# A change to a kernel

A Trainium2 kernel in raw Bass. Each change is traced through the code before it is run; then its result is given, and at the end why.

## The inputs

From the reference program:

~~~python
D_MODEL = 1024
BATCH = 1
SEQ = 256
DEPTH = 2
EPS = 1e-6
GRID_W = 64
D_MIX = D_MODEL
HEAD_DIM = 64
ATT_HEADS = (D_MIX // 2) // HEAD_DIM
ATT_KV_HEADS = 2
ATT_GROUP = ATT_HEADS // ATT_KV_HEADS
ATT_WIDTH = ATT_HEADS * HEAD_DIM
KV_WIDTH = ATT_KV_HEADS * HEAD_DIM
ATT_SCALE = HEAD_DIM ** -0.5
Q_BLOCK = 128
ROPE_THETA = 10000.0
ROPE_AXIS_DIM = HEAD_DIM // 2
HGRN_WIDTH = D_MIX // 4
HGRN_DK = 64
HGRN_DV = 64
HGRN_HEADS = HGRN_WIDTH // HGRN_DV
HGRN_CHUNK = 16
CONV_WIDTH = D_MIX - ATT_WIDTH - HGRN_WIDTH
CONV_KERNEL = 31
CONV_PAD = (CONV_KERNEL - 1) // 2
D_FF = 4 * D_MODEL
IN_COLS = ATT_WIDTH + 2 * KV_WIDTH + 5 * HGRN_WIDTH + 2 * CONV_WIDTH
N_A_LAYERS = DEPTH // 2
N_B_LAYERS = DEPTH - N_A_LAYERS
DN_ALPHA = (2.0 * DEPTH) ** 0.25
DN_BETA = (8.0 * DEPTH) ** -0.25
LN_EPS = 1e-5
HEAD_NORM_EPS = 1e-6
MIX_WIDTH = D_MODEL
MEM_LEN = 256
MEM_HEADS = 4
MEM_HEAD_DIM = D_MODEL // 16
MEM_WIDTH = MEM_HEADS * MEM_HEAD_DIM
GLA_HEADS = 4
GLA_GATE_RANK = 16
def setup_inputs(seed=0):
    out = dict(first_inputs(seed))
    for name, value in second_inputs(seed + 1).items():
        if name != "x":
            out[name + "_2"] = value
    return out
def setup_inputs(seed=0):
    import zlib
    import numpy as np
    out = dict(_drawn_inputs(seed))
    spreads = {}
    factors = {'q_norm': 5.952,
     'k_norm': 6.797,
     'conv_ln_b': 4.442,
     'a_b_gate_2': 8.0,
     'a_norm_g_2': 21.918}
    for name, (base, spread) in spreads.items():
        noise = np.random.default_rng([zlib.crc32(name.encode()), seed]).standard_normal(out[name].shape)
        drawn = base * np.exp(spread * noise) if base else spread * noise
        out[name] = jnp.asarray(drawn.astype(out[name].dtype))
    for name, factor in factors.items():
        out[name] = (out[name] * factor).astype(out[name].dtype)
    return out
~~~

## The kernel

This version passes the check below. Parts that the changes do not touch are left out, as marked.

~~~python
from contextlib import ExitStack
import numpy as np
import concourse.bass as bass
from concourse import mybir
F32 = mybir.dt.float32
BF16 = mybir.dt.bfloat16
F32R = mybir.dt.float32r
I32 = mybir.dt.int32
U32 = mybir.dt.uint32
ALU = mybir.AluOpType
ACT = mybir.ActivationFunctionType
AX = mybir.AxisListType
P = 128
TOK = 256
TT = TOK // P
D = 1024
KT = D // P
DEPTH = 2
HP = 2048
SLOTS = 4
# ... lines 21 to 32 left out
MEM_H = 4
SLOT_H = 6
# ... lines 35 to 42 left out
PAIRS = KEYS // 2
# ... lines 44 to 58 left out
N_IN, N_OUT, N_UP, N_DOWN = 10, 4, 16, 16
N_FIRST = [N_IN + N_OUT + 1 + N_UP + N_DOWN + (1 if l == 0 else 0) for l in range(DEPTH)]
N_MIX2, N_WQ, N_DENSE, N_SHARED = [11, 10], 8, 2 * PAIRS, 6
# ... lines 62 to 65 left out
HP_SECOND = [sum(N_FIRST), HP_SHARED + N_SHARED]
# ... lines 67 to 93 left out
    def mark(self, ins, s=None, n=1):
        s = self.own if s is None else s
        self.count[s.name] = self.count.get(s.name, 0) + n
        ins.then_inc(s, n)
        return self.count[s.name]
    def step(self, ins, s=None):
        s = self.own if s is None else s
        self.eng.wait_ge(s, self.mark(ins, s))
def build(nc, stream, x_in, mem_in, const_in, par_in, lb_in, par2_in, wg2_in, mask_in, lev_in, rows_in, sk_in, out):
    ctx = ExitStack()
    with ctx:
        sems = {}
        def sem(name):
            if name not in sems:
                sems[name] = ctx.enter_context(nc.semaphore(name))
            return sems[name]
# ... lines 110 to 119 left out
        HI = [at(f"hi{i}", [P, HP], F32R) for i in range(SLOTS)]
        LO = [at(f"lo{i}", [P, HP], F32R) for i in range(SLOTS)]
        XH = at("xh", [P, KT, TOK], F32R)
        XL = at("xl", [P, KT, TOK], F32R)
# ... lines 124 to 177 left out
        def flat(t):
            return t.rearrange("p a b -> p (a b)")
# ... lines 180 to 183 left out
        MIX2 = at("mix2", [P, KT, TOK])
# ... lines 185 to 268 left out
        PS = [ctx.enter_context(nc.psum_tensor(f"lin{i}", [P, 512], F32)) for i in range(4)]
        M = [ctx.enter_context(nc.psum_tensor(f"m{i}", [P, 512], F32)) for i in range(4)]
# ... lines 271 to 274 left out
        raw_loaded = [sem(f"raw_loaded{i}") for i in range(SLOTS)]
        bank_free = [sem(f"bank_free{i}") for i in range(4)]
        hi_ready, lo_ready, hp_used = sem("hi_ready"), sem("lo_ready"), sem("hp_used")
# ... lines 278 to 283 left out
        def reads_before(i):
            return sum(read_out[j] for j in range(i % 4, i, 4))
        def evicted(eng, i, it=0):
            eng.wait_ge(bank_free[i % 4], reads_before(i) + 1 + it)
        block = ctx.enter_context(nc.Block())
        @block.sync
        def _(sp):
# ... lines 291 to 296 left out
            with sp.Fori(1, rounds) as g:
                for i in range(SLOTS):
                    sp.wait_ge(lo_ready, g * SLOTS + (i + 1 - SLOTS))
                    sp.dma_start(RAW[:, i, :], stream[g * SLOTS + i]).then_inc(raw_loaded[i], 16)
            for i in range(SLOTS * rounds, N_HP):
                sp.wait_ge(lo_ready, i + 1 - SLOTS)
                sp.dma_start(RAW[:, i % SLOTS, :], stream[i]).then_inc(raw_loaded[i % SLOTS], 16)
# ... lines 304 to 364 left out
        def _(act):
            a = Steps(act, sem("act_step"))
            nxt = [0]
            def hi(i, it=0):
                act.wait_ge(raw_loaded[i % SLOTS], 16 * (i // SLOTS + 1) + it * 16)
                if i >= SLOTS:
                    act.wait_ge(hp_used, i + 1 - SLOTS + it * SLOTS)
                act.activation(HI[i % SLOTS][:], RAW[:, i % SLOTS, :], ACT.Copy).then_inc(hi_ready, 1)
            def hi_to(n):
                while nxt[0] < min(n, N_HP):
                    hi(nxt[0])
                    nxt[0] += 1
# ... lines 377 to 401 left out
            def mem_evict(g):
                i = HP_MEM[g]
                act.wait_ge(hp_used, i + 1)
                act.activation(KVM[g][:], PS[i % 4][:], ACT.Copy).then_inc(bank_free[i % 4], 1)
# ... lines 406 to 408 left out
            for l in range(DEPTH):
# ... lines 410 to 417 left out
                else:
                    hi_to(h0 + 3)
                    act.wait_ge(hp_used, h0)
# ... lines 421 to 435 left out
                for u in range(N_IN):
                    hi_to(h0 + u + 4)
                    i = h0 + u
                    act.wait_ge(hp_used, i + 1)
# ... lines 440 to 451 left out
                    ins.then_inc(bank_free[i % 4], 1)
# ... lines 453 to 474 left out
                def conv_silu(n):
                    if n == 4:
                        act.wait_ge(sem("cvar_done"), l + 1)
                        rstd(XX[:, 1, 0:256], PS[1][:, 256:512], 256, EPS, sem("crs_ready"))
# ... lines 479 to 482 left out
                    elif n == 6:
                        act.wait_ge(sem("mix_ready"), l + 1)
                        a.mark(act.activation(flat(XH[:, 4:8, :]), flat(MIXF[:, 4:8, :]), ACT.Copy), sem("mixh_ready"))
                eight_heads_act(act, a, l, more_diags, conv_silu)
                a.step(act.activation(flat(XH[:, 0:4, :]), flat(MIXF[:, 0:4, :]), ACT.Copy), sem("mixh_ready"))
# ... lines 488 to 496 left out
                hi_to(h1 + 2)
                xh_evict(1 + 2 * l, lambda k: par(l, "norm_mlp", k))
                mem_evict(2 * l)
                hi_to(h1 + 3)
                with act.Fori(0, N_UP // 4) as it:
                    for u in range(4):
                        hi(h1 + u + 3, it)
                        act.wait_ge(hp_used, h1 + u + 1 + it * 4)
                        act.wait_ge(sem("hid_ready"), 16 * l + u + 1 + it * 4)
                        act.activation(RB[:, u % 2, :], PS[(h1 + u) % 4][:], ACT.Relu).then_inc(bank_free[(h1 + u) % 4], 1)
# ... lines 507 to 510 left out
                hi_to(h1 + N_UP + N_DOWN + 2)
            for l in range(DEPTH):
                s0 = HP_SECOND[l]
                act.wait_ge(sem("x_ready"), 2 * l + 1)
                act.wait_ge(hp_used, HP_SHARED if l > 0 else s0)
# ... lines 516 to 518 left out
                hi_to(HP_SHARED + 2 if l > 0 else s0 + 3)
                xh_evict(4 + 2 * l)
                if l > 0:
                    for u in range(N_SHARED):
                        hi_to(HP_SHARED + u + 4)
                        i = HP_SHARED + u
                        act.wait_ge(hp_used, i + 1)
                        b = PS[i % 4]
# ... lines 527 to 530 left out
                        ins.then_inc(bank_free[i % 4], 1)
                def mixing_panel(u):
                    hi_to(s0 + u + 4)
                    i = s0 + u
                    act.wait_ge(hp_used, i + 1)
                    b = PS[i % 4]
                    if l == 0 and u >= 5:
                        t, j = (GV, u - 5) if u < 8 else (GR, u - 8)
                        ins = act.activation(t[:, :, 256 * j:256 * j + 256], b[:].rearrange("p (t n) -> p t n", t=2), ACT.Copy)
                    else:
                        t = (QM if u == 4 else GQ[:, 2 * u:2 * u + 2, :] if u < 2 else GK[:, 2 * u - 4:2 * u - 2, :]) if l == 0 \
                            else QM if u == 0 else QD[:, 2 * u - 2:2 * u, :]
                        ins = act.activation(flat(t[:] if t is QM else t), b[:], ACT.Copy)
                    ins.then_inc(bank_free[i % 4], 1)
                k96 = slice(0, GLA_K)
                if l == 0:
                    for u in range(4):
                        mixing_panel(u)
# ... lines 549 to 555 left out
                    mixing_panel(4)
# ... lines 557 to 561 left out
                    mixing_panel(5)
                else:
                    mixing_panel(0)
                p0 = 6 if l == 0 else 1
                attention_act(act, a, 16 + 4 * l, MEM_H, HEAD ** -0.5, lambda n: MIX2[64 * (n % 2):64 * (n % 2) + 64, 6 + n // 2, :],
                              lambda n: 64 * (n % 2), PM2, PT2,
                              panel=lambda n: mixing_panel(p0 + n))
                p1 = p0 + MEM_H + 1
                def mix_high(a0, a1):
                    a.mark(act.activation(flat(XH[:, a0:a1, :]), flat(MIX2[:, a0:a1, :]), ACT.Copy), sem(f"mix_high{l}"))
                if l == 0:
                    mix_high(6, 8)
                    hi_to(s0 + N_MIX2[l] + 3)
# ... lines 575 to 589 left out
                            a.step(ins)
                    rstd(SMALL[:, 48:56], SMALL[:, 48:56], GLA_V, EPS, sem("grs_ready"))
                    act.wait_ge(sem("got_done"), 1)
                    for kt in range(6):
                        ins = act.activation(XH[:, kt, :], M[kt // 2][:, 256 * (kt % 2):256 * (kt % 2) + 256], ACT.Copy, scale=P2[:, 4 + kt:5 + kt])
# ... lines 595 to 621 stand in the diff
                rstd(SMALL[:, 60:62], SMALL[:, 56:60].rearrange("p (t k) -> p t k", k=2)[:, :, 1], 1, LN_EPS, sem("ln_rstd"))
                def head_scores(h):
                    act.wait_ge(sem("keysc_done"), PH * l + h + 1)
                    a.mark(act.activation(SC[:, :, 2 * h:2 * h + 2, :], M[h % 4][:].rearrange("p (t s k) -> p t s k", t=TT, s=2), ACT.Copy), sem("keysc_ready"))
                act.wait_ge(sem("x_ready"), 2 * l + 2)
                act.dma_start(x_scr, X[:]).then_inc(sem("x_spilled"), 16)
                act.dma_start(SK[:], sk_in[l]).then_inc(sem("keys_loaded"), 16)
                hi_to(w0 + 3)
# ... lines 630 to 632 left out
                for u in range(N_WQ):
                    hi_to(w0 + u + 4)
                    i = w0 + u
                    act.wait_ge(hp_used, i + 1)
                    act.activation(flat(QP[:, 2 * u:2 * u + 2, :]), PS[i % 4][:], ACT.Copy).then_inc(bank_free[i % 4], 1)
# ... lines 638 to 642 left out
                def gelu(s):
                    act.wait_ge(hp_used, d0 + u_at(s) + 1)
                    if s >= AHEAD:
                        act.wait_ge(sem("al_ready"), s00 + s - AHEAD + 1)
                    elif s == TABLE_END:
                        for i in range(2):
                            act.wait_ge(sem(f"table_stored{i}"), 16 * (STORES // 2) * (l + 1))
                    act.activation(H[:, s % AHEAD, :], PS[s % 4][:], ACT.Gelu).then_inc(sem("ge_ready"), 1)
                def act_high(s):
                    act.wait_ge(sem("a_ready"), s00 + s + 1)
                    if s >= 2:
                        act.wait_ge(hp_used, d0 + v_at(s - 2) + 1)
# ... lines 655 to 667 left out
                for s in range(AHEAD):
                    hi_to(d0 + s + 4)
                    for c in range(2):
                        for k in units_at(s, KT * c, KT * c + KT):
# ... lines 672 to 702 left out
                hi_to(d0 + N_DENSE + 2)
                act.wait_ge(sem("ln_var"), 2 * l + 2)
                rstd(SMALL[:, 60:62], SMALL[:, 56:60].rearrange("p (t k) -> p t k", k=2)[:, :, 1], 1, LN_EPS, sem("ln_rstd"))
        def eight_heads_dve(dve, v, l, between):
# ... lines 707 to 748 left out
        def _(dve):
            v = Steps(dve, sem("dve_step"))
            nxt = [0]
            def lo(i, it=0):
                dve.wait_ge(hi_ready, i + 1 + it * 4)
                dve.tensor_tensor(LO[i % SLOTS][:], RAW[:, i % SLOTS, :], HI[i % SLOTS][:].bitcast(F32), ALU.subtract).then_inc(lo_ready, 1)
            def lo_to(n):
                while nxt[0] < min(n, N_HP):
                    lo(nxt[0])
                    nxt[0] += 1
# ... lines 759 to 774 left out
            def residual(h):
                for u in range(4):
# ... lines 777 to 779 left out
                    dve.wait_ge(hp_used, h + 3 + n)
                    xv = X[:, tt, 512 * n:512 * n + 512]
                    dve.tensor_tensor(xv, xv, PS[(h + u) % 4][:], ALU.add).then_inc(bank_free[(h + u) % 4], 1)
# ... lines 783 to 787 left out
            v.step(dve.tensor_tensor(LBS[:, 4:8], LBS[:, 4:8], LBS[:, 8:12], ALU.subtract), sem("lb_shifted"))
# ... lines 789 to 800 left out
            for l in range(DEPTH):
# ... lines 802 to 885 left out
                def mix_low(a, b, n):
                    dve.wait_ge(sem("mixh_ready"), n)
                    v.step(dve.tensor_tensor(flat(XL[:, a:b, :]), flat(MIXF[:, a:b, :]), flat(XH[:, a:b, :].bitcast(F32)), ALU.subtract), sem("mixl_ready"))
                def other_outputs(n):
# ... lines 890 to 897 left out
                    elif n == 2:
                        dve.wait_ge(sem("diag_used"), 2 * CONV_K * (l + 1))
                        for ct in range(2):
                            c = slice(256 * ct, 256 * ct + 256)
                            v.step(dve.tensor_scalar(AC[:, c], PS[1][:, c], par(l, "cb", ct), None, ALU.add), sem("cy0_ready"))
# ... lines 903 to 919 left out
                    elif n == 6:
                        dve.wait_ge(sem("ceg_ready"), l + 1)
                        v.step(dve.tensor_tensor(flat(MIXF[:, 6:8, :]), AC[:], EG[:], ALU.mult), sem("mix_ready"))
                    elif n == 7:
                        mix_low(4, 8, 2 * l + 1)
                lo_to(h0 + N_IN + N_OUT)
                eight_heads_dve(dve, v, l, other_outputs)
                mix_low(0, 4, 2 * l + 2)
                if l == 0:
                    for kp in range(4):
                        dve.wait_ge(sem("memh_ready"), kp + 1)
                        m = slice(2 * kp, 2 * kp + 2)
                        v.mark(dve.tensor_tensor(flat(MEML[:, m, :]), M[kp][:], flat(MEMH[:, m, :].bitcast(F32)), ALU.subtract), sem("meml_ready"))
                residual(h0 + N_IN)
                h1 = h0 + N_IN + N_OUT + 1
                norm_rows(XS2, 2 * l + 2)
                xl_evict(1 + 2 * l, lambda k: par(l, "norm_mlp", k))
                lo_to(h1 + 3)
                with dve.Fori(0, N_UP // 4) as it:
                    for u in range(4):
                        lo(h1 + u + 3, it)
                        dve.wait_ge(bank_free[(h1 + u) % 4], reads_before(h1 + u) + 1 + it)
# ... lines 942 to 945 left out
                        dve.tensor_tensor(flat(HL[:, at_, :]), SQ[:], flat(HH[:, at_, :].bitcast(F32)), ALU.subtract)\
# ... lines 947 to 952 left out
                lo_to(h1 + N_UP + N_DOWN + 2)
                residual(h1 + N_UP + N_DOWN - 4)
            STATS = SMALL[:, 64:112].rearrange("p (t c k) -> p t c k", t=TT, k=6)
            def layer_norm(n, chunks):
# ... lines 957 to 959 left out
                for tt in range(TT):
                    ins = dve.scalar_tensor_tensor(out=X[:, tt, :], in0=X[:, tt, :], scalar=SMALL[:, 56 + 2 * tt:57 + 2 * tt], in1=ROWS[:, 0, :],
                                                   op0=ALU.subtract, op1=ALU.mult)
# ... lines 963 to 984 left out
            for l in range(DEPTH):
                s0 = HP_SECOND[l]
                xl_evict(4 + 2 * l)
                lo_to(HP_SHARED + 2 if l > 0 else s0 + 3)
                if l == 0:
                    lo_to(s0 + 7)
# ... lines 991 to 997 left out
                    v.step(dve.tensor_tensor(flat(LG[k96]), flat(LG[k96]), flat(EXA[k96]), ALU.subtract))
                    v.step(dve.tensor_tensor_scan(flat(B[k96]), flat(SM[k96]), flat(LG[k96]), 0.0, ALU.mult, ALU.add))
                    bc = B[k96].rearrange("p h (n c) -> p (h n) c", c=GLA_C)
                    v.step(dve.tensor_tensor(KE[k96].rearrange("p h (n c) -> p (h n) c", c=GLA_C),
                                             bc[:, :, GLA_C - 1].unsqueeze(2).to_broadcast([GLA_K, 16, GLA_C]), bc, ALU.subtract), sem("cum_ready"))
                    lo_to(s0 + 8)
                    dve.wait_ge(sem("gexp_ready"), 1)
                    v.mark(dve.tensor_tensor(flat(KE[k96]), flat(KE[k96]), flat(GK[k96]), ALU.mult))
                    v.mark(dve.tensor_tensor(flat(KTD[k96]), flat(EXB[k96]), flat(GK[k96]), ALU.mult))
                    v.step(dve.scalar_tensor_tensor(out=flat(QTD[k96]), in0=flat(GQ[k96]), scalar=GLA_K ** -0.5, in1=flat(EXA[k96]),
                                                    op0=ALU.mult, op1=ALU.mult), sem("gqk_ready"))
                p0 = s0 + (6 if l == 0 else 1)
                lo_to(p0 + 3)
# ... lines 1011 to 1017 stand in the diff
                    dve.wait_ge(sem("gatt_done"), 1)
                    cm = cst("causal").unsqueeze(1).to_broadcast([P, 8, GLA_C])
                    v.step(dve.scalar_tensor_tensor(out=ATT[:], in0=cm, scalar=3.0e38, in1=M[0][:].rearrange("p (a c) -> p a c", c=GLA_C),
                                                    op0=ALU.mult, op1=ALU.min))
# ... lines 1022 to 1041 left out
                else:
# ... lines 1043 to 1052 left out
                    def slot_sum(n):
# ... lines 1054 to 1056 left out
                        c = 49 + 2 * (n % 2)
                        o = PD[:, (n // 2) % 2, n % 2, :]
                        v.mark(dve.reciprocal(SMALL[:, 53:54], SMALL[:, c:c + 1]))
                        v.step(dve.tensor_tensor(S3[:, n % 2, 0:256], S3[:, n % 2, 0:256], S3[:, n % 2, 256:512], ALU.add))
                        v.step(dve.tensor_tensor(S3[:, n % 2, 0:256], S3[:, n % 2, 0:256], S3[:, n % 2, 512:768], ALU.add))
# ... lines 1062 to 1073 stand in the diff
                        if kt % 2 == 0:
                            dve.wait_ge(sem("mix_high0"), kt // 2 + 2)
# ... lines 1076 to 1084 stand in the diff
                lo_to(w0)
                for u in range(4):
                    i = s0 + N_MIX2[l] + u
                    n, tt = divmod(u, 2)
                    if u >= 2:
                        lo_to(w0 + u - 1)
                    dve.wait_ge(hp_used, s0 + N_MIX2[l] + 3 + n)
                    xv = X[:, tt, 512 * n:512 * n + 512]
                    dve.scalar_tensor_tensor(out=xv, in0=xv, scalar=DN_ALPHA, in1=PS[i % 4][:], op0=ALU.mult, op1=ALU.add).then_inc(bank_free[i % 4], 1)
# ... lines 1094 to 1098 left out
                lo_to(w0 + 3)
# ... lines 1100 to 1118 left out
                v.step(dve.tensor_tensor(GX[:], BS[:], BS[:, :, 0:1].to_broadcast([P, TT * PH, TOPK]), ALU.subtract), sem("gx_shifted"))
                dve.wait_ge(lo_ready, d0 + POOL_LO)
                nxt[0] = d0 + POOL_LO
                lo_to(d0 + POOL_LO + 1)
# ... lines 1123 to 1128 left out
                v.mark(dve.tensor_tensor(BF[:, 3, :], BF[:, 3, :], BF[:, 1, :], ALU.subtract))
                v.step(dve.scalar_tensor_tensor(out=BF[:, 2, :], in0=BF[:, 2, :], scalar=FULL * TOPK / NARROW - FULL, in1=BF[:, 0, :],
                                                op0=ALU.subtract, op1=ALU.subtract))
                v.step(dve.tensor_tensor(BF[:, 2:4, :], BF[:, 2:4, :], WIDE[:].unsqueeze(1).to_broadcast([P, 2, TT * PH * TOPK]), ALU.mult))
                v.step(dve.tensor_tensor(JF[:].rearrange("p s g k -> p s (g k)"), BF[:, 0:2, :], BF[:, 2:4, :], ALU.add))
                lo_to(d0 + POOL_LO + 2)
                for side in range(2):
# ... lines 1136 to 1139 left out
                    lo_to(d0 + POOL_LO + (3 if side == 0 else 6))
# ... lines 1141 to 1143 left out
                    if side == 0:
                        lo_to(d0 + POOL_LO + 4)
# ... lines 1146 to 1150 left out
                lo_to(d0 + TABLE_AT + 1)
# ... lines 1152 to 1171 left out
                def act_low(s):
                    dve.wait_ge(sem("ah_ready"), s00 + s + 1)
                    dve.tensor_tensor(AL[s % 2][:], H[:, s % AHEAD, :], AH[s % 2][:].bitcast(F32), ALU.subtract).then_inc(sem("al_ready"), 1)
                for s in range(TABLE_AT, TABLE_END):
                    for k in units_at(s, 0, KT):
                        one_hots(k)
                    lo_to(d0 + s + 2)
                    for k in units_at(s, KT, 2 * KT):
                        one_hots(k)
                lo_to(d0 + AHEAD)
# ... lines 1182 to 1195 left out
                lo_to(d0 + N_DENSE + 2)
# ... lines 1197 to 1211 left out
        def _(pool):
# ... lines 1213 to 1222 left out
            for g in range(1, N_MEM):
                if g == 1:
                    pool.wait_ge(hp_used, HP_MEM[1] - 4)
                elif g == 2:
# ... lines 1227 to 1231 left out
            for l in range(DEPTH):
                d0 = HP_DENSE[l]
                w0, s00 = d0 - N_WQ, PAIRS * l
                pool.wait_ge(lo_ready, w0 + 3)
                for i in range(w0 + 3, d0 + POOL_LO):
                    pool.wait_ge(hi_ready, i + 1)
                    pool.tensor_tensor(LO[i % SLOTS][:], RAW[:, i % SLOTS, :], HI[i % SLOTS][:].bitcast(F32), ALU.subtract).then_inc(lo_ready, 1)
# ... lines 1239 to 1246 left out
        def _(pe):
            def warm(n, bank):
                for _ in range(n):
                    pe.matmul(bank[:, 0:256], cst("ident"), CST[:, 0:256], start=True, stop=True)
            def transposes(inst, src, ready, n=0, bank=M[0]):
                warm(n, bank)
# ... lines 1253 to 1259 left out
            def three(out_, ah, al, bh, bl, first, last, **kw):
                pe.matmul(out_, ah, bh, start=first, stop=False, **kw)
                pe.matmul(out_, ah, bl, start=False, stop=False, **kw)
                return pe.matmul(out_, al, bh, start=False, stop=last, **kw)
            def hp_wait(i, it=0, bank=True):
                pe.wait_ge(lo_ready, i + 1 + it * 4)
                if bank and reads_before(i) > 0:
                    pe.wait_ge(bank_free[i % 4], reads_before(i) + it)
            def half(i, modes, it=0, hh=XH, hl=XL, k0=0, first=True, last=True, between=lambda c: None, inst=None):
                hp_wait(i, it, first)
                def operand(start, k):
                    if inst is not None and start and k % 2 == 0:
                        pe.wait_ge(sem("xl_ready"), 4 * inst + k // 2 + 1)
                s, b = i % SLOTS, PS[i % 4]
                wh, wl = (t[s][:].rearrange("p (k n) -> p k n", k=KT) for t in (HI, LO))
                if modes == "rr":
                    for tt in range(TT):
                        for k in range(KT):
                            operand(tt == 0, k)
                            ins = three(b[:, 256 * tt:256 * tt + 256], hh[:, k0 + k, P * tt:P * tt + P], hl[:, k0 + k, P * tt:P * tt + P],
                                        wh[:, k, :], wl[:, k, :], first and k == 0 and (last or tt == 0), last and k == KT - 1, skip_group_check=not (first and last))
                else:
                    for c, mode in enumerate(modes):
                        if c == 1:
                            between(0)
                        n = slice(P * c, P * c + P)
                        if mode == "c":
                            for k in range(KT):
                                operand(c == 0, k)
                                ins = three(b[:, 256 * c:256 * c + 256], wh[:, k, n], wl[:, k, n], hh[:, k, :], hl[:, k, :], k == 0, k == KT - 1)
                        else:
                            for tt in range(TT):
                                for k in range(KT):
                                    ins = three(b[:, 256 * c + P * tt:256 * c + P * tt + P], hh[:, k, P * tt:P * tt + P], hl[:, k, P * tt:P * tt + P],
# ... lines 1294 to 1309 stand in the diff
                    g = g0 + n
                    if n >= 2:
                        pe.wait_ge(sem("exp_ready"), g - 1)
                    for qt in range(2):
                        ins = pe.matmul(M[g % 2][:, 256 * qt:256 * qt + 256], q(n)[:, P * qt:P * qt + P], k(n), start=True, stop=True)
# ... lines 1315 to 1338 left out
            def mem_panel(g):
                pe.wait_ge(*((sem("meml_ready"), 4) if g == 0 else (sem("memt_loaded"), 32 * g)))
                half(HP_MEM[g], "rr" if g % 2 else "cc", hh=MEMH, hl=MEML)
            for l in range(DEPTH):
# ... lines 1343 to 1346 left out
                def products(st):
# ... lines 1348 to 1352 left out
                    last = [None, None]
                    for d in range(2):
                        for ht in range(2):
                            for tt in range(TT):
                                for j in range(2):
                                    o, c = slice(64 * j, 64 * j + 64), 256 * ht
                                    to = M[j][:, 256 * d + P * ht:256 * d + P * ht + P]
                                    if 1 <= st <= LEVELS:
                                        m, t = 1 << (st - 1), slice(c + P * tt, c + P * tt + P)
                                        last[j] = pe.matmul(to[:, 64 * tt:64 * tt + 64].rearrange("p (b m) -> p b m", m=m), KS[o, d, t],
                                                            halves(QS[o, d, t], m)[:, :, 1 - d, :], start=True, stop=True)
                                    elif tt == 0:
                                        key, query = c + P * d, c + P * (d if st == 0 else 1 - d)
                                        kt, qt = (ACC[o, key:key + P], Q[o, query:query + P]) if st == 0 else                                             (KS[o, d, key:key + P], QS[o, d, query:query + P])
                                        last[j] = pe.matmul(to, kt, qt, start=True, stop=True)
                    for ins in last:
                        ins.then_inc(sem("hsc_done"), 1)
                def values(st):
                    pe.wait_ge(sem("hsm_ready"), 2 * (STEPS * l + st + 1))
                    last = [None, None]
                    for d in range(2):
                        for ht in range(2):
                            for tt in range(TT):
                                for j in range(2):
                                    o, c, h = slice(64 * j, 64 * j + 64), 256 * ht, 2 * ht + j
                                    sc = SS[:, st % 2, j, 256 * d + P * ht:256 * d + P * ht + P]
                                    if 1 <= st <= LEVELS:
                                        m = 1 << (st - 1)
                                        last[j] = pe.matmul(halves(M[3][o, c + P * tt:c + P * tt + P], m)[:, :, 1 - d, :], VR[:, tt, 64 * h:64 * h + 64],
                                                            sc[:, 64 * tt:64 * tt + 64].rearrange("p (b m) -> p b m", m=m),
                                                            start=False, stop=False, skip_group_check=True)
                                    elif tt == 0:
                                        query = c + P * (d if st == 0 else 1 - d)
                                        last[j] = pe.matmul(M[3][o, query:query + P], VR[:, d, 64 * h:64 * h + 64], sc, start=(st == 0 and d == 0 and ht == 0),
                                                            stop=(st > LEVELS), skip_group_check=True)
                    for ins in last:
# ... lines 1389 to 1480 left out
                for u in range(N_OUT):
# ... lines 1482 to 1491 left out
                    wide(h0 + N_IN + u, h0 + N_IN, u % 2, XH, XL, 4 - 4 * (u // 2), u < 2, u >= 2)
                h1 = h0 + N_IN + N_OUT + 1
                mem_panel(2 * l)
                transposes(1 + 2 * l, XS2, lambda: pe.wait_ge(sem("rows_ready"), 2 * l + 2), 2)
                with pe.Fori(0, N_UP // 4) as it:
                    for u in range(4):
                        half(h1 + u, "cc", it, inst=2 * l + 1 if u == 0 else None)
                h2 = h1 + N_UP
                for u in range(N_DOWN):
                    pe.wait_ge(sem("hid_ready"), 16 * l + 2 * (u // 2) + 4)
                    wide(h2 + u, h2, u % 2, HH, HL, 4 * (u // 2), u < 2, u >= N_DOWN - 2)
            k96 = slice(0, GLA_K)
            for l in range(DEPTH):
                s0 = HP_SECOND[l]
                transposes(4 + 2 * l, X, lambda: pe.wait_ge(sem("x_ready"), 2 * l + 1), 22 if l > 0 else 0, PS[3])
                warm(5, PS[3])
                if l > 0:
                    for u in range(N_SHARED):
                        half(HP_SHARED + u, "cc" if u < 3 else "rr", inst=6 if u == 0 else None)
                def mixing_panel(u):
                    half(s0 + u, "rr" if l == 0 and u >= 5 else "cc", inst=4 if l == 0 and u == 0 else None)
                if l == 0:
                    for u in range(4):
                        mixing_panel(u)
                    evicted(pe, s0)
# ... lines 1517 to 1521 left out
                    mixing_panel(4)
                    mixing_panel(5)
                    pe.wait_ge(sem("lsig_ready"), 1)
                else:
                    mixing_panel(0)
                    pe.wait_ge(sem("mix_loaded1"), 48)
                evicted(pe, s0 + (4 if l == 0 else 0))
                p0 = 6 if l == 0 else 1
                attention_pe(16 + 4 * l, MEM_H, lambda n: QM[64 * (n % 2):64 * (n % 2) + 64, n // 2, :],
                             lambda n: KVL[64 * (n % 2):64 * (n % 2) + 64, 256 * (n // 2):256 * (n // 2) + 256],
                             lambda n, kt: KVL[:, 512 + 256 * kt + 64 * n:512 + 256 * kt + 64 * n + 64], lambda n: 64 * (n % 2), PM2, PT2,
                             panel=lambda n: mixing_panel(p0 + n))
                p1 = p0 + MEM_H + 1
                pe.wait_ge(sem("o_ready"), 16 + MEM_H * (l + 1))
                if l == 0:
                    for u in range(4):
                        evicted(pe, s0 + N_MIX2[l] - 4 + u)
# ... lines 1539 to 1573 left out
                    warm(11, M[0])
# ... lines 1575 to 1580 left out
                else:
                    def slot_scores(n):
                        if n >= 1:
                            pe.wait_ge(sem("dsc_read"), n)
                        sl, qt = divmod(n, 2)
                        evicted(pe, s0 + 1 + (GROUPS * sl + GROUPS - 1) // 2)
                        for g in range(GROUPS):
                            ins = pe.matmul(M[g // 2][:, 256 * (g % 2):256 * (g % 2) + 256], QD[:, GROUPS * sl + g, P * qt:P * qt + P],
                                            KD[:, sl, :], start=True, stop=True)
# ... lines 1590 to 1599 stand in the diff
                        for kt in range(2):
# ... lines 1601 to 1620 stand in the diff
                transposes(5 + 2 * l, X, lambda: pe.wait_ge(sem("x_ready"), 2 * l + 2), 22 if l > 0 else 12)
                def head_scores(h):
                    evicted(pe, w0 + h)
                    if h >= 4:
                        pe.wait_ge(sem("keysc_ready"), PH * l + h - 3)
# ... lines 1626 to 1631 left out
                for u in range(N_WQ):
                    half(w0 + u, "cc", inst=5 + 2 * l if u == 0 else None)
# ... lines 1634 to 1647 left out
                def expert_in(i, b, ready, it=0, between=lambda q: None):
                    pe.wait_ge(lo_ready, d0 + i + 1 + it * 8)
                    if ready is not None:
                        pe.wait_ge(sem("ge_ready"), ready + it * 4)
                    wh, wl = (t[(d0 + i) % SLOTS][:].rearrange("p (k n) -> p k n", k=KT) for t in (HI, LO))
                    for c in range(2):
                        n = slice(P * c, P * c + P)
                        for k in range(KT):
                            between(KT * c + k)
                            ins = three(b[:, 256 * c:256 * c + 256], wh[:, k, n], wl[:, k, n], XH[:, k, :], XL[:, k, :], k == 0, k == KT - 1)
                    ins.then_inc(hp_used, 1)
                def expert_out(i, s, it=0, per=8):
                    pe.wait_ge(lo_ready, d0 + i + 1 + it * per)
                    pe.wait_ge(sem("al_ready"), s00 + s + 1 + it * 4)
                    vh, vl = (t[(d0 + i) % SLOTS][:].rearrange("p (b n) -> p b n", b=2) for t in (HI, LO))
                    for bi in range(2):
                        for tt in range(TT):
                            for n in range(2):
                                c = slice(512 * n, 512 * n + 512)
                                m = slice(256 * bi + P * tt, 256 * bi + P * tt + P)
                                ins = three(M[2 * tt + n][:], AH[s % 2][:, m], AL[s % 2][:, m], vh[:, bi, c], vl[:, bi, c], False, False, skip_group_check=True)
                    ins.then_inc(hp_used, 1)
                for s in range(AHEAD):
# ... lines 1671 to 1673 left out
                    expert_in(s, PS[s % 4], s00 + s - 3 if s >= 4 else None, between=units)
# ... lines 1675 to 1684 left out
                for n in range(4):
                    for j in range(4):
                        pe.matmul(M[n][:, P * j:P * j + P], cst("zero"), cst("zero"), start=(j == 0), stop=False, skip_group_check=True)
                with pe.Fori(0, (PAIRS - AHEAD) // 4) as it:
                    for j in range(4):
                        expert_out(AHEAD + 2 * j, j, it)
                        expert_in(AHEAD + 2 * j + 1, PS[j], s00 + AHEAD + j - 3, it)
# ... lines 1692 to 1694 left out
                for n in range(4):
                    ins = pe.matmul(M[n][:, 0:P], cst("zero"), cst("zero"), start=False, stop=True, skip_group_check=True)
                ins.then_inc(sem("f_done"), 1)
def _half_panels(w):
    n = w.shape[1]
    return w.reshape(KT, P, n // 256, 256).transpose(2, 1, 0, 3).reshape(n // 256, P, HP)
# ... lines 1701 to 1821 left out
~~~

## The check

Each version is built for the chip and then run in the instruction-level simulator with its race detector on. The run must end, and the outputs must be finite and agree with the reference within bounds. A version can fail by a data race, a semaphore race, a deadlock, NaN or inf, wrong values, a read of memory that it has not written, or a refusal by the build. The simulator fills memory that was never written with NaN and refuses most reads of bytes that still belong to an earlier tile. The race detector takes semaphore waits and drains, with what follows from them, as order. Queue order serves between TensorE's matmuls and transposes, except in the row-tile case below; on another engine it does not order a compute instruction's write after an earlier compute instruction's read, whatever the distance. It also counts as data races, when nothing orders them, two engines on one PSUM bank and 32-partition quadrant, reads included; two matmuls from different row tiles of one tiling mode into one bank and quadrant; and two Pool instructions in which different Q7 cores both read or both write the same 16 partitions, the cores being counted from each operand's start partition. A wait on an engine's compute instruction covers its earlier compute instructions. Most reads of SBUF or PSUM bytes last written under another tensor's name are refused, padding included.

## Change 1, to the kernel above

~~~diff
--- before.py
+++ after.py
@@ -595,27 +595,34 @@
                         if kt % 2 == 1:
                             a.mark(ins, sem("mix_high0"))
                 else:
-                    def slot_out(sl):
+                    def slot_turned(sl):
                         act.wait_ge(sem("dpt_done"), sl + 1)
                         a.mark(act.activation(flat(PTD[:]), M[2][:], ACT.Copy), sem("dpt_ready"))
+                    def slot_out(sl):
                         if p1 + sl < N_MIX2[l]:
                             mixing_panel(p1 + sl)
+                        if sl == SLOT_H - 3:
+                            act.wait_ge(sem("do_ready"), 3)
+                            mix_high(0, 3)
+                        elif sl == SLOT_H - 2:
+                            hi_to(s0 + N_MIX2[l] + N_OUT)
+                            mix_high(6, 8)
                         act.wait_ge(sem("dpv_done"), sl + 1)
                         a.mark(act.activation(MIX2[:, sl, :], M[3][:, 0:256], ACT.Copy), sem("do_ready"))
+                        if sl >= SLOT_H - 3:
+                            act.wait_ge(sem("do_ready"), sl + 1)
+                            mix_high(sl, sl + 1)
                     for n in range(2 * SLOT_H):
+                        if n >= 3 and n % 2 == 1:
+                            slot_turned(n // 2 - 1)
                         act.wait_ge(sem("dnb_ready"), n + 1)
                         c = 48 + 2 * (n % 2)
                         a.mark(act.activation(S3[:, n % 2, :], S3[:, n % 2, :], ACT.Exp, scale=KEYS ** -0.5, bias=SMALL[:, c:c + 1],
                                               accum_out=SMALL[:, c + 1:c + 2]), sem("dexp_ready"))
                         if n >= 3 and n % 2 == 1:
                             slot_out(n // 2 - 1)
-                    act.wait_ge(sem("do_ready"), SLOT_H - 1)
-                    mix_high(0, SLOT_H - 1)
-                    mix_high(6, 8)
+                    slot_turned(SLOT_H - 1)
                     slot_out(SLOT_H - 1)
-                    act.wait_ge(sem("do_ready"), SLOT_H)
-                    mix_high(SLOT_H - 1, SLOT_H)
-                    hi_to(s0 + N_MIX2[l] + 3)
                 w0 = s0 + N_MIX2[l] + N_OUT2[l]
                 hi_to(w0 + 3)
                 act.wait_ge(sem("ln_var"), 2 * l + 1)
@@ -1011,7 +1018,7 @@
                 attention_dve(dve, v, 16 + 4 * l, MEM_H, HEAD ** -0.5, PM2, between=lambda n: lo_to(p0 + 4 + n))
                 def mix_low(a, b, n):
                     dve.wait_ge(sem(f"mix_high{l}"), n)
-                    v.mark(dve.tensor_tensor(flat(XL[:, a:b, :]), flat(MIX2[:, a:b, :]), flat(XH[:, a:b, :].bitcast(F32)), ALU.subtract))
+                    v.mark(dve.tensor_tensor(flat(XL[:, a:b, :]), flat(MIX2[:, a:b, :]), flat(XH[:, a:b, :].bitcast(F32)), ALU.subtract), sem(f"mix_low{l}"))
                 if l == 0:
                     lo_to(s0 + N_MIX2[l])
                     mix_low(6, 8, 1)
@@ -1062,12 +1069,17 @@
                         v.step(dve.tensor_scalar(o, S3[:, n % 2, 0:256], SMALL[:, 53:54], None, ALU.mult), sem("dsm_ready"))
                     lo_to(s0 + 9)
                     slot_max(0)
+                    o = s0 + N_MIX2[l]
+                    weights = {4: o, 6: o + 1, 8: o + 2, 10: o + 3, 11: o + N_OUT}
                     for n in range(2 * SLOT_H):
-                        if n == 4:
-                            lo_to(s0 + N_MIX2[l])
+                        if n == 9:
+                            mix_low(0, 3, 1)
+                            mix_low(3, 4, 2)
                         if n + 1 < 2 * SLOT_H:
                             slot_max(n + 1)
                         slot_sum(n)
+                        if n in weights:
+                            lo_to(weights[n])
                 lo_to(s0 + N_MIX2[l] + 3)
                 if l == 0:
                     for kt in range(6):
@@ -1076,9 +1088,9 @@
                         v.mark(dve.scalar_tensor_tensor(out=XL[:, kt, :], in0=M[kt // 2][:, 256 * (kt % 2):256 * (kt % 2) + 256], scalar=P2[:, 4 + kt:5 + kt],
                                                         in1=XH[:, kt, :].bitcast(F32), op0=ALU.mult, op1=ALU.subtract))
                 else:
-                    mix_low(0, SLOT_H - 1, 1)
-                    mix_low(6, 8, 2)
-                    mix_low(SLOT_H - 1, SLOT_H, 3)
+                    mix_low(6, 8, 3)
+                    mix_low(4, 5, 4)
+                    mix_low(5, 6, 5)
                 dve.wait_ge(sem("dve_step"), v.count["dve_step"])
                 v.step(dve.memset(SMALL[:, 46:47], 0.0), sem("mix2l_ready"))
                 w0 = s0 + N_MIX2[l] + N_OUT2[l]
@@ -1294,16 +1306,18 @@
                                                 wh[:, k, n], wl[:, k, n], k == 0, k == KT - 1)
                 ins.then_inc(hp_used, 1)
                 between(1)
-            def wide(i, i0, n, hh, hl, k0, first, last):
+            def wide(i, i0, n, hh, hl, k0, first, last, low={}):
                 pe.wait_ge(lo_ready, i + 1)
                 wh, wl = (t[i % SLOTS][:].rearrange("p (k n) -> p k n", k=KT // 2) for t in (HI, LO))
                 for tt in range(TT):
                     j = i0 + 2 * n + tt
                     if first and reads_before(j) > 0:
                         pe.wait_ge(bank_free[j % 4], reads_before(j))
-                    for k in range(KT // 2):
+                    for k in (2, 3, 0, 1):
+                        if k in low and tt == 0:
+                            pe.wait_ge(sem("mix_low1"), low[k])
                         ins = three(PS[j % 4][:], hh[:, k0 + k, P * tt:P * tt + P], hl[:, k0 + k, P * tt:P * tt + P], wh[:, k, :], wl[:, k, :],
-                                    first and k == 0, last and k == KT // 2 - 1, skip_group_check=True)
+                                    first and k == 2, last and k == 1, skip_group_check=True)
                 ins.then_inc(hp_used, 1)
             def attention_pe(g0, heads, q, k, val, part, PM=PM, PT=PT, panel=lambda n: None):
                 def scores(n):
@@ -1590,10 +1604,7 @@
                         ins.then_inc(sem("dsc_done"), 1)
                     slot_scores(0)
                     slot_scores(1)
-                    for sl in range(SLOT_H):
-                        if sl + 1 < SLOT_H:
-                            slot_scores(2 * sl + 2)
-                            slot_scores(2 * sl + 3)
+                    def slot_turns(sl):
                         pe.wait_ge(sem("dsm_ready"), 2 * sl + 2)
                         if sl >= 1:
                             pe.wait_ge(sem("dpt_ready"), sl)
@@ -1601,20 +1612,51 @@
                             for qt in range(2):
                                 ins = pe.transpose(M[2][:, 256 * kt + P * qt:256 * kt + P * qt + P], PD[:, sl % 2, qt, P * kt:P * kt + P], cst("ident"))
                         ins.then_inc(sem("dpt_done"), 1)
-                        if p1 + sl < N_MIX2[l]:
-                            mixing_panel(p1 + sl)
+                    def slot_values(sl):
                         pe.wait_ge(sem("dpt_ready"), sl + 1)
                         if sl >= 1:
                             pe.wait_ge(sem("do_ready"), sl)
                         for kt in range(2):
                             ins = pe.matmul(M[3][:, 0:256], VD[:, kt, P * sl:P * sl + P], PTD[:, kt, :], start=(kt == 0), stop=(kt == 1))
                         ins.then_inc(sem("dpv_done"), 1)
+                    def out_half(u, tt):
+                        o = s0 + N_MIX2[l]
+                        pe.wait_ge(sem("mix_low1"), 2)
+                        pe.wait_ge(lo_ready, o + u + 1)
+                        j = o + 2 * u + tt
+                        if reads_before(j) > 0:
+                            pe.wait_ge(bank_free[j % 4], reads_before(j))
+                        wh, wl = (t[(o + u) % SLOTS][:].rearrange("p (k n) -> p k n", k=KT // 2) for t in (HI, LO))
+                        for k in range(KT // 2):
+                            ins = three(PS[j % 4][:], XH[:, k, P * tt:P * tt + P], XL[:, k, P * tt:P * tt + P], wh[:, k, :], wl[:, k, :],
+                                        k == 0, False, skip_group_check=True)
+                        if tt == 1:
+                            ins.then_inc(hp_used, 1)
+                    for sl in range(SLOT_H - 2):
+                        slot_scores(2 * sl + 2)
+                        def second(c):
+                            if c == 0:
+                                slot_scores(2 * sl + 3)
+                                slot_turns(sl)
+                        half(s0 + p1 + sl, "cc", between=second)
+                        slot_values(sl)
+                    slot_scores(2 * SLOT_H - 2)
+                    out_half(0, 0)
+                    slot_scores(2 * SLOT_H - 1)
+                    slot_turns(SLOT_H - 2)
+                    out_half(0, 1)
+                    slot_values(SLOT_H - 2)
+                    out_half(1, 0)
+                    slot_turns(SLOT_H - 1)
+                    out_half(1, 1)
+                    slot_values(SLOT_H - 1)
                     pe.wait_ge(sem("do_ready"), SLOT_H)
                     pe.wait_ge(sem("dsc_read"), 2 * SLOT_H)
-                warm(7, M[3])
-                pe.wait_ge(sem("mix2l_ready"), l + 1)
-                for u in range(N_OUT):
-                    wide(s0 + N_MIX2[l] + u, s0 + N_MIX2[l], u % 2, XH, XL, 4 * (u // 2), u < 2, u >= 2)
+                if l == 0:
+                    warm(7, M[3])
+                    pe.wait_ge(sem("mix2l_ready"), 1)
+                for u in range(2 * l, N_OUT):
+                    wide(s0 + N_MIX2[l] + u, s0 + N_MIX2[l], u % 2, XH, XL, 4 * (u // 2), u < 2, u >= 2, {2: 3, 0: 4, 1: 5} if l > 0 and u == 2 else {})
                 w0 = s0 + N_MIX2[l] + N_OUT2[l]
                 if l == 0:
                     mem_panel(3)
~~~

### Trace

1. Hunks in order.
 - ACT, l = 1: `slot_out` is split into `slot_turned` (M[2] to PTD) and `slot_out` (panel eviction, M[3] to MIX2). `mix_high` becomes five pieces: (0,3), (3,4), (6,8), (4,5), (5,6). `hi_to(s0 + N_MIX2[l] + N_OUT)` moves into slot 4.
 - DVE `mix_low`: marks the new semaphore `mix_low{l}` instead of `dve_step`.
 - DVE slot loop: `mix_low` at n = 9, and `weights` spreads the `lo_to` calls.
 - DVE tail: `mix_low` with thresholds 3, 4, 5.
 - PE `wide`: k order 2,3,0,1 and optional waits on `mix_low1`.
 - PE slot loop: new order, with `out_half` into PS banks. For l = 1 the `warm` and the `mix2l_ready` wait go.

2. Constants for l = 1: N_MIX2 = 10 and p0 = 1, so p1 = 1+4+1 = 6. Let o = s0+10. Panels 6..9 are paired with slots 0..3, and SLOT_H-2 = 4, so PE's unconditional `half(s0 + p1 + sl, ...)` covers exactly panels 6..9. QD has 2·9 = 18 groups over 6 slots, so GROUPS = 3. `slot_scores` then needs panel 1+(3sl+2)//2 evicted: 2, 3, 5, 6, 8, 9 for slots 0..5.

3. Does the count on `mix_high1` match its readers? ACT at sl = 3: (0,3) gives 1, then (3,4) gives 2. At sl = 4: (6,8) gives 3, (4,5) gives 4. At sl = 5: (5,6) gives 5. DVE waits (0,3,1), (3,4,2), (6,8,3), (4,5,4), (5,6,5). Each threshold names the piece it reads. DVE's increments of `mix_low1` follow the same order 1..5. PE waits 2 before tiles 0..3, and `{2: 3, 0: 4, 1: 5}` with k0 = 4 means tiles 6,7 at 3, tile 4 at 4, tile 5 at 5. All agree, with one incrementing engine for each semaphore.

4. XH is overwritten while mixing panels may still read it? `mix_high(0, 3)` at sl = 3 follows `mixing_panel(9)`, whose `act.wait_ge(hp_used, i + 1)` covers panel 9, the last reader of the old XH and XL. DVE's XL write waits on `mix_high1`, so it inherits that order. The source MIX2[0:3] is covered by `act.wait_ge(sem("do_ready"), 3)`; single tiles wait `do_ready` sl+1. MIX2[6:8] is passed to `attention_act` as its output, earlier on ACT's queue, and the `do_ready` waits cover earlier ACT work. No gap.

5. PTD and M[2] reuse: `slot_turned(1)` at n = 5 writes PTD after `slot_out(0)` at n = 3 waited `dpv_done` 1, so PE's reads are over. `slot_turns(sl)` waits `dpt_ready` sl before rewriting M[2]. `slot_values(sl)` waits `do_ready` sl before rewriting M[3]. PD's reuse guard in `slot_sum` lies in lines 1054 to 1056, which are left out. On the printed lines, `slot_sum(4)` follows `slot_max(5)`, which consumes scores 5; PE issues these after `slot_turns(0)`, so a guard on `dpt_done` would be satisfiable.

6. Can early trips deadlock? PE: scores 0, 1, 2, panel 6 column 0, scores 3, turns(0), column 1, values(0). Panel 6 needs `lo_ready` s0+7; DVE did `lo_to(s0+9)`. Scores 3 needs `dsc_read` 3, from `slot_max(2)` at DVE n = 1. turns(0) needs `dsm_ready` 2, from `slot_sum(1)`, after exp(1) on ACT. ACT n = 3 waits `dpt_done` 1, then dnb 4 (scores 3 precedes turns(0)), then panel 6, then `dpv_done` 1. The chain only goes forward. `between` runs at c == 1 and again at the end; `second` ignores c = 1.

7. Middle trip, panel 9 with n = 9. Panel 9's LO comes from `lo_to(o)` after `slot_sum(4)`; it needs hi(s0+9), issued in ACT's `mixing_panel(6)` by `hi_to(s0+10)` at n = 3. DVE n = 9 starts with `mix_low(0,3,1)`, before `slot_max(10)`. Does ACT need `slot_max(10)` to get there? ACT at n = 9 needs `dpt_done` 4 (turns(3): scores 9 and `dsm_ready` 8, both earlier) and dnb 10, from `slot_max(9)` at DVE n = 8. Then `mixing_panel(9)` does `hi_to(s0+13)`: hi(o+2) needs `hp_used` s0+9, panel 8, and its RAW load needs `lo_ready` s0+9. All are met. Then values(3) on PE gives `dpv_done` 4, and `mix_high1` reaches 2. No cycle.

8. Last trips. PE: scores 10 need `dsc_read` 10 and panel 9 evicted, both earlier. `out_half(0,0)` needs `mix_low1` 2 and `lo_ready` o+1 (DVE n = 6, with hi(o) from `mixing_panel(7)`). Scores 11 need `slot_max(10)`, which DVE does after its `mix_low`. turns(4) needs `dsm_ready` 10, from `slot_sum(9)`. values(4) needs `dpt_ready` 5, from ACT n = 11 start. ACT n = 11 then needs dnb 12, from `slot_max(11)` on scores 11, already issued. `slot_out(4)`: hi(o+3) needs `hp_used` o and a RAW load behind `lo_ready` o. `out_half(1,0)` needs `lo_ready` o+2, DVE n = 8, hi(o+1) from `mixing_panel(8)`. DVE n = 10 `lo_to(o+3)` uses hi(o+2); n = 11 `lo_to(o+4)` uses hi(o+3), which ACT issues before waiting on `dpv_done` 5. turns(5) needs `dsm_ready` 12, which `slot_sum(11)` sets before that `lo_to`. ACT's final `slot_turned(5)` and `slot_out(5)` follow. It drains.

9. PSUM accumulation. `out_half` covers o+2u+tt for u, tt in {0,1}: all four PS banks, after `bank_free` at `reads_before(j)`, including panels 6..9. Start is at k == 0 only. `wide` for u = 2, 3 passes first = False and k0 = 4, with stop at k == 1. Each bank has one group over 128 partitions × 512 columns; interleaved scores go to M[0], M[1], transposes to M[2], values to M[3]. The Trainium skill's PSUM page says a `first_mm` clears only its own bank, so the open PS groups survive. In the other `wide` calls the first k is 2, where start now lies, and the last is 1, where stop lies.

10. Is `hp_used` still in panel order? `out_half` increments only at tt == 1: panel o, then o+1, then `wide` o+2 and o+3. DVE's residual waits o+3 and o+4, unchanged in meaning. ACT's later `hi_to(w0 + 3)` therefore reuses slots after their readers.

11. Removed order for l = 1. `mix2l_ready` had ordered XL before `wide`; `mix_low1` 5 replaces it, and u = 3 follows on PE. PE still waits `dsc_read` 12 and `do_ready` 6 before the next `transposes` touches M[0]. For l = 0, `mix_low(6, 8, 1)` no longer raises `dve_step`: could the memset announce it early? The later kt loop marks `dve_step`, and the wait on that count covers earlier DVE work, so tiles 6,7 are done. For l = 1 the memset's announcement has no waiter on PE.

12. Names: `o` in the DVE loop is separate from `slot_sum`'s local `o`; `second` is called within its own iteration. Two more semaphores are small growth.

13. The riskiest new access is the early XH/XL overwrite at slot 3, closed by `mixing_panel(9)`'s `hp_used` wait ahead of `mix_high(0, 3)`. The riskiest cycle, DVE stopping at n = 9 for ACT, closes because ACT needs only `slot_max(9)`. No fault was found; the residual doubt lies in the lines left out. The forecast is a pass.

Verdict before the run: it passes the check (chance of passing: 88 in 100).

### Result

The version passed the check. It also gave the right result on a Trainium2 chip.

## Why change 1 passed

A near version failed with a data race:

~~~text
RaceCondition: Single-core race (core 0)
READ(mix2_107) without proper synchronization with prior op WRITE(mix2_107) which is Activation instruction #1021, but this READ is only synchronized with Activation instructions through #1020.
Prior Instruction I-2644 : ACT Activation wait:S[dpv_done]>=3 out=[dt.float32@mix2_107_set+512:[[2048, 128], [1, 256]]] in=[dt.float32@m3_set:[[512, 128], [1, 256]], 0, 1, 0] func=ActivationFunctionType.Copy  update:S[do_ready]++1
Current Instruction I-2656 : ACT Activation out=[dt.float32r@xh_58_set:[[2048, 128], [1, 768]]] in=[dt.float32@mix2_107_set:[[2048, 128], [1, 768]], 0, 1, 0] func=ActivationFunctionType.Copy  update:S[mix_high1]++1
~~~

From that version to this one:

~~~diff
--- before.py
+++ after.py
@@ -603,4 +603,5 @@
                             mixing_panel(p1 + sl)
                         if sl == SLOT_H - 3:
+                            act.wait_ge(sem("do_ready"), 3)
                             mix_high(0, 3)
                         elif sl == SLOT_H - 2:
~~~

A place where the new schedule breaks if one line is left out is `mix_high(0, 3)` on ACT at `sl == SLOT_H - 3`. It reads `MIX2[:, 0:3, :]`, and ACT itself wrote those tiles with `act.activation(MIX2[:, sl, :], M[3][:, 0:256], ACT.Copy)`, marked on `do_ready`. The third of those writes is in `slot_out(2)`.

The near version lacks `act.wait_ge(sem("do_ready"), 3)`. Its message names the pair: the write whose update is `S[do_ready]++1` and which waits `dpv_done` >= 3, so slot 2, and the read of 768 columns, three tiles, whose update is `S[mix_high1]++1`. The read was synchronized only through ACT instruction #1020, one short of the write #1021. Queue order on ACT did not count.

The rule comes from the message, for an activation that reads what an earlier activation wrote. Same-engine waits are often required because pipelines are deep. With the line, the read starts after the third increment of `do_ready`. The later single tiles have their own wait, `act.wait_ge(sem("do_ready"), sl + 1)`.

The XH overwrite is held separately by the `hp_used` wait in `mixing_panel(p1 + sl)`.

The trace in hindsight. The forecast was right. Step 4 decided it: it quoted `act.wait_ge(sem("do_ready"), 3)` as covering the source tiles 0 to 2, which is the line the near version lacked. Step 13 then ranked the XH/XL overwrite as riskiest; the near run shows the MIX2 read failing once its wait is gone, while the `hp_used` wait stood in both versions.

Recounted and sound: `mix_high1` 1 to 5, `mix_low1` 3, 4, 5 for tiles 6 and 7, 4, 5, and GROUPS = 3. Step 5 left PD's reuse guard to unprinted lines, and step 4 took `attention_act`'s write of tiles 6 and 7 from its argument. The run settles both, and the deadlock doubts of steps 6 to 8, for this schedule.

To carry over. When a change moves a ScalarE read nearer to the ScalarE instruction that wrote its bytes, check that a wait that covers the last writer (on its own semaphore count or on that of a later ScalarE compute instruction, for example) or an explicit drain stands between them, since order on that queue alone was refused here.
